# A change to a kernel

A Trainium2 kernel in Tile. Each change is traced through the code before it is run; then its result is given, and at the end why.

## The inputs

From the reference program:

~~~python
D_MODEL = 2048
BATCH = 1
SEQ = 256
DEPTH = 2
GRID_W = 64
POOL_WINDOWS = (2, 4, 8, 16)
POOL_GROUPS = 4
POOL_GROUP_W = D_MODEL // 16
POOL_W = POOL_GROUPS * POOL_GROUP_W
ATT_HEAD_DIM = 128
ATT_HEADS = (D_MODEL - POOL_W) // ATT_HEAD_DIM
ATT_KV_HEADS = 4
ATT_GROUP = ATT_HEADS // ATT_KV_HEADS
Q_W = ATT_HEADS * ATT_HEAD_DIM
KV_W = ATT_KV_HEADS * ATT_HEAD_DIM
Q_BLOCK = 128
ROPE_THETA = 10000.0
AB_IN_W = POOL_W + Q_W + 2 * KV_W
AB_OUT_W = POOL_W + Q_W
MLSTM_HEADS = 8
MLSTM_HEAD_DIM = D_MODEL // MLSTM_HEADS
MLSTM_W = MLSTM_HEADS * MLSTM_HEAD_DIM
MLSTM_CHUNK = 64
C_IN_W = 4 * MLSTM_W + 4 * MLSTM_HEADS
FORGET_BIAS = 3.0
D_FF = 5632
CONV_WIDTH = 3
NORM_EPS = 1e-6
kernel_name = "hybrid_pool_gqa_mlstm_convffn_encoder"
_drawn_inputs = setup_inputs
def setup_inputs(seed: int = 0) -> dict:
    key = jax.random.key(seed)
    ks = jax.random.split(key, 20)
    n_even = (DEPTH + 1) // 2
    n_odd = DEPTH // 2
    f32 = jnp.float32
    def dense(k, shape, fan_in):
        return jax.random.normal(k, shape, f32) * (fan_in ** -0.5)
    def gain(k, shape):
        return 1.0 + 0.02 * jax.random.normal(k, shape, f32)
    x = jax.random.normal(ks[0], (BATCH, SEQ, D_MODEL), f32)
    norm_mix = gain(ks[1], (DEPTH, D_MODEL))
    norm_ffn = gain(ks[2], (DEPTH, D_MODEL))
    w_in_ab = dense(ks[3], (n_even, D_MODEL, AB_IN_W), D_MODEL)
    pool_w = dense(ks[4], (n_even, POOL_GROUPS, POOL_GROUP_W, POOL_GROUP_W), POOL_GROUP_W)
    pool_scale = gain(ks[5], (n_even, POOL_W))
    q_norm = gain(ks[6], (n_even, ATT_HEAD_DIM))
    k_norm = gain(ks[7], (n_even, ATT_HEAD_DIM))
    w_out_ab = dense(ks[8], (n_even, AB_OUT_W, D_MODEL), AB_OUT_W)
    w_in_c = dense(ks[9], (n_odd, D_MODEL, C_IN_W), D_MODEL)
    gate_base = jnp.array([0.0, FORGET_BIAS, 0.0, FORGET_BIAS], f32)[None, :, None]
    b_gate_c = (gate_base + 0.1 * jax.random.normal(ks[10], (n_odd, 4, MLSTM_HEADS), f32)).reshape(
        n_odd, 4 * MLSTM_HEADS
    )
    h_norm_c = gain(ks[11], (n_odd, MLSTM_W))
    w_out_c = dense(ks[12], (n_odd, MLSTM_W, D_MODEL), MLSTM_W)
    w_up = dense(ks[13], (DEPTH, D_MODEL, 2 * D_FF), D_MODEL)
    conv_w = dense(ks[14], (DEPTH, CONV_WIDTH, 2 * D_FF), CONV_WIDTH)
    conv_b = 0.02 * jax.random.normal(ks[15], (DEPTH, 2 * D_FF), f32)
    w_down = dense(ks[16], (DEPTH, D_FF, D_MODEL), D_FF)
    return {
        "x": x,
        "norm_mix": norm_mix,
        "norm_ffn": norm_ffn,
        "w_in_ab": w_in_ab,
        "pool_w": pool_w,
        "pool_scale": pool_scale,
        "q_norm": q_norm,
        "k_norm": k_norm,
        "w_out_ab": w_out_ab,
        "w_in_c": w_in_c,
        "b_gate_c": b_gate_c,
        "h_norm_c": h_norm_c,
        "w_out_c": w_out_c,
        "w_up": w_up,
        "conv_w": conv_w,
        "conv_b": conv_b,
        "w_down": w_down,
    }
def setup_inputs(seed=0):
    import zlib
    import numpy as np
    out = dict(_drawn_inputs(seed))
    spreads = {}
    factors = {'pool_scale': 4.151,
     'q_norm': 8.0,
     'k_norm': 8.0,
     'h_norm_c': 23.05,
     'norm_ffn': 3.138,
     'conv_b': 3.208}
    for name, (base, spread) in spreads.items():
        noise = np.random.default_rng([zlib.crc32(name.encode()), seed]).standard_normal(out[name].shape)
        drawn = base * np.exp(spread * noise) if base else spread * noise
        out[name] = jnp.asarray(drawn.astype(out[name].dtype))
    for name, factor in factors.items():
        out[name] = (out[name] * factor).astype(out[name].dtype)
    return out
~~~

## The kernel

This version passes the check below.

~~~python
from contextlib import ExitStack
import numpy as np
import concourse.bass as bass
import concourse.tile as tile
from concourse import mybir
from concourse._compat import with_exitstack
F32 = mybir.dt.float32
F32R = mybir.dt.float32r
AF = mybir.ActivationFunctionType
ALU = mybir.AluOpType
AX = mybir.AxisListType
PSUM = bass.MemoryType.PSUM
P = 128
D = 2048
S = 256
KT = D // P
GRID_W = 64
THETA = 10000.0
EPS = 1e-6
HD = 128
HEADS = 12
KVH = 4
GROUP = HEADS // KVH
WINDOWS = (2, 4, 8, 16)
MH = 8
MD = 256
DFF = 5632
FT = DFF // P
FCH = [8, 8, 8, 8, 8, 4]
CH = 8
NEG = -1.0e30
ATT_PARTS = [[4 + h for h in range(8)], [0, 1, 2, 3], [4 + h for h in range(8, 12)]]
ML_PARTS = [list(range(12)), list(range(12, 16))]
C_GAIN = 0
C_ID = 64
C_ONE = C_ID + P
C_CONV = C_ONE + P
C_PSC = C_CONV + 2 * 88 * 4
C_HN = C_PSC + 4
NC_ALL = C_HN + 16
A_QN = 0
A_COS = A_QN + 512
A_PW = A_COS + 512
A_INV = A_PW + 512
NC_ATT = A_INV + 1024
M_MSK = 0
M_BG = M_MSK + 512
NC_ML = M_BG + 32
class Stream:
    def __init__(self, nc, wpool, spool, srcs, load_ahead, split_ahead):
        self.nc, self.wpool, self.spool, self.srcs = nc, wpool, spool, srcs
        self.la, self.sa = load_ahead, split_ahead
        self.w, self.hl = {}, {}
        self.n_load = self.n_split = self.at = 0
    def _load(self):
        i = self.n_load
        w = self.wpool.tile([P, CH * P], F32, tag="w", name=f"w{i}")
        self.nc.sync.dma_start(w, self.srcs[i])
        self.w[i] = w
        self.n_load += 1
    def _split(self):
        i = self.n_split
        w = self.w.pop(i)
        hl = self.spool.tile([P, 2, CH * P], F32R, tag="hl", name=f"hl{i}")
        self.nc.scalar.copy(hl[:, 0, :], w)
        self.nc.vector.tensor_sub(hl[:, 1, :], w, hl[:, 0, :].bitcast(F32))
        self.hl[i] = hl
        self.n_split += 1
    def ahead(self, i):
        n = len(self.srcs)
        while self.n_load < min(n, i + self.la + 1):
            if self.n_load >= self.n_split + self.la - self.sa + 1:
                self._split()
            self._load()
        while self.n_split < min(n, i + self.sa + 1):
            self._split()
    def next(self):
        i = self.at
        self.ahead(i)
        self.at += 1
        return self.hl.pop(i)
class Weave:
    def __init__(self):
        self.t, self.q = 0.0, []
    def add(self, gen, delay=0.0):
        e = [self.t + delay, gen]
        self.q.append(e)
        return e
    def _run(self, e):
        try:
            e[0] = self.t + next(e[1])
        except StopIteration:
            self.q.remove(e)
    def tick(self, dt):
        self.t += dt
        for e in self.q:
            if e[0] <= self.t:
                self._run(e)
                break
    def until(self, done):
        while self.q and not done():
            e = min(self.q, key=lambda e: e[0])
            self.t = max(self.t, e[0])
            self._run(e)
@with_exitstack
def trunk(ctx: ExitStack, tc: tile.TileContext, xT, call, catt, cml, wgate, weights, out):
    nc = tc.nc
    v, a, g, pe = nc.vector, nc.scalar, nc.gpsimd, nc.tensor
    def pool(name, bufs, **kw):
        return ctx.enter_context(tc.tile_pool(name=name, bufs=bufs, **kw))
    cp = pool("const", 1)
    xp = pool("xres", 1)
    actp = pool("act", 1)
    wp = pool("wraw", 6)
    sp = pool("wsplit", 4)
    smp = pool("small", 2)
    sm1 = pool("small1", 1)
    mmp = pool("mm", 2, space=PSUM)
    psp = pool("ps", 4, space=PSUM)
    cst = cp.tile([P, NC_ALL], F32, tag="call", name="cst")
    a.dma_start(cst[:, :C_CONV], call[:, :C_CONV])
    x = xp.tile([P, KT, S], F32, tag="x", name="x")
    st = Stream(nc, wp, sp, weights, 5, 2)
    for i in range(4):
        nc.sync.dma_start(x[:, 4 * i : 4 * i + 4, :], xT[:, 4 * i : 4 * i + 4, :])
        st.n_load < 3 and st._load()
    a.dma_start(cst[:, C_CONV:], call[:, C_CONV:])
    wv = Weave()
    ident = cst[:, C_ID : C_ID + P]
    ones = cst[:, C_ONE : C_ONE + P]
    def gain(n, k):
        c = C_GAIN + n * KT + k
        return cst[:, c : c + 1]
    def mm(out_, lhsT, rhs, start, stop):
        pe.matmul(out_, lhsT, rhs, start=start, stop=stop, skip_group_check=True)
    def rsqrt(ss, n, scale, name):
        t = smp.tile([P, n], F32, tag=f"rv{n}", name=f"rv_{name}")
        v.tensor_scalar(t, ss, scale, EPS, ALU.mult, ALU.add)
        y = smp.tile([P, n], F32, tag=f"ry{n}", name=f"ry_{name}")
        g.tensor_tensor(y, t, mhalf[:, :n], ALU.pow)
        e = smp.tile([P, n], F32, tag=f"re{n}", name=f"re_{name}")
        v.tensor_mul(e, y, y)
        v.tensor_mul(e, e, t)
        v.tensor_scalar(e, e, -0.5, 1.5, ALU.mult, ALU.add)
        v.tensor_mul(e, e, y)
        return e
    mhalf = cp.tile([P, 8], F32, tag="mhalf", name="mhalf")
    v.memset(mhalf, -0.5)
    class Norm:
        def __init__(self, n):
            self.n = n
            self.xx = actp.tile([P, KT, 2, S], F32R, tag="A", name=f"xx{n}")
            self.acc = sm1.tile([P, S], F32, tag="acc", name=f"acc{n}")
            self.done = 0
        def add(self, k, cnt):
            n = self.n
            for j in range(k, k + cnt):
                a.activation(self.xx[:, j, 0, :], x[:, j, :], AF.Copy, scale=gain(n, j))
                v.scalar_tensor_tensor(
                    self.xx[:, j, 1, :], x[:, j, :], gain(n, j),
                    self.xx[:, j, 0, :].bitcast(F32), ALU.mult, ALU.subtract)
                if self.done == 0:
                    a.activation(self.acc, x[:, j, :], AF.Square)
                else:
                    sq = smp.tile([P, S], F32, tag="sq", name=f"sq{n}_{j}")
                    a.activation(sq, x[:, j, :], AF.Square)
                    g.tensor_add(self.acc, self.acc, sq)
                self.done += 1
        def finish(self):
            n = self.n
            pt = psp.tile([P, 512], F32, tag="ps", name=f"nps{n}")
            for t in range(2):
                mm(pt[:, t : t + 1], self.acc[:, t * P : t * P + P], ones[:, 0:1], True, True)
            self.rcol = rsqrt(pt[:, 0:2], 2, 1.0 / D, f"n{n}")
            yield 2.5
            dg = smp.tile([P, 2, P], F32, tag="sq", name=f"dg{n}")
            for t in range(2):
                v.tensor_scalar_mul(dg[:, t, :], ident, self.rcol[:, t : t + 1])
            yield 1.0
            pr = psp.tile([P, 512], F32, tag="ps", name=f"npr{n}")
            mm(pr[:, 0:S], ones, dg.rearrange("p a b -> p (a b)"), True, True)
            self.R = sm1.tile([P, S], F32, tag="R", name=f"R{n}")
            v.tensor_copy(self.R, pr[:, 0:S])
        def finish_now(self):
            for _ in self.finish():
                pass
    def stat_group(act, kts, name):
        ps = mmp.tile([P, 2, 2, S], F32, tag="mm", name=name)
        stat_part(ps, act, kts, True, True)
        return ps
    def stat_part(ps, act, kts, first, last):
        n = len(kts)
        hl = None
        for i, k in enumerate(kts):
            if i % 4 == 0:
                hl = st.next()
            src = act(k)
            for m in range(2):
                c = ((i % 4) * 2 + m) * P
                mm(ps[:, m].rearrange("p a b -> p (a b)"), hl[:, 0, c : c + P],
                   src.rearrange("p a b -> p (a b)"), first and i == 0, False)
                mm(ps[:, m, 1, :], hl[:, 1, c : c + P], src[:, 0, :], False, last and i == n - 1)
            wv.tick(0.645)
    def mov_group(act, name):
        ps = mmp.tile([P, 2, 512], F32, tag="mm", name=name)
        hl = None
        for k in range(KT):
            if k % 2 == 0:
                hl = st.next()
            src = act(k)
            c = (k % 2) * 512
            for t in range(2):
                xh, xl = src[:, 0, t * P : t * P + P], src[:, 1, t * P : t * P + P]
                mm(ps[:, t, :], xh, hl[:, 0, c : c + 512], k == 0, False)
                mm(ps[:, t, :], xh, hl[:, 1, c : c + 512], False, False)
                mm(ps[:, t, :], xl, hl[:, 0, c : c + 512], False, k == KT - 1)
            wv.tick(1.29)
        return ps
    def gather(tp, ps, name):
        tb = tp.tile([P, 2, S], F32, tag="tb", name=f"tb_{name}")
        a.copy(tb, ps[:, :, 1, :])
        v.tensor_add(tb, ps[:, :, 0, :], tb)
        return tb
    def bc(ap, n):
        return ap.unsqueeze(1).to_broadcast([ap.shape[0], n, ap.shape[1]])
    def out_proj(cat, norm, tp, name, parts, ready):
        pss = [mmp.tile([P, 2, 2, S], F32, tag="mm", name=f"op{name}_{i}") for i in range(2)]
        for i, kts in enumerate(parts):
            ready(i)
            for ps in pss:
                stat_part(ps, cat, kts, i == 0, i == len(parts) - 1)
        for d2 in range(KT // 2):
            ps = pss[d2] if d2 < 2 else stat_group(cat, sum(parts, []), f"op{name}_{d2}")
            u = gather(tp, ps, f"op{name}_{d2}")
            xs = x[:, 2 * d2 : 2 * d2 + 2, :]
            g.tensor_add(xs, xs, u)
            norm.add(2 * d2, 2)
    def attention_layer(norm, nxt):
        with ExitStack() as es:
            def lp(name, bufs):
                return es.enter_context(tc.tile_pool(name=name, bufs=bufs, reuse_waits="tile"))
            kp, tp, t1p = lp("att_c", 1), lp("att_t", 2), lp("att_1", 1)
            kc = tp.tile([P, A_PW], F32, tag="rot", name="katt")
            a.dma_start(kc, catt[:, :A_PW])
            catb = [actp.tile([P, 8, 2, S], F32R, tag=f"B{i}", name=f"cat{i}") for i in range(2)]
            def cat(k):
                return catb[k // 8][:, k % 8]
            tab = kp.tile([P, 4, 2, P], F32, tag="tab", name="tab")
            for i in range(4):
                gn = kc[:, A_QN + i * P : A_QN + (i + 1) * P]
                tr = kc[:, A_COS + (i % 2) * 2 * P : A_COS + (i % 2 + 1) * 2 * P]
                g.tensor_mul(tab[:, i], tr.rearrange("p (t d) -> p t d", t=2), bc(gn, 2))
            def block(ps, ti, dst, name):
                rot = tp.tile([P, 2, 512], F32, tag="rot", name=f"rot_{name}")
                q0s, t2s = [], []
                for t in range(2):
                    q0 = tp.tile([P, 512], F32, tag="q0", name=f"q0_{name}{t}")
                    a.activation(q0, ps[:, t, :], AF.Copy, scale=norm.rcol[:, t : t + 1])
                    g.tensor_mul(rot[:, t, :].rearrange("p (h d) -> p h d", h=4),
                                 q0.rearrange("p (h d) -> p h d", h=4), bc(tab[:, ti, t], 4))
                    t2 = t1p.tile([P, 512], F32, tag=f"qt2{t}", name=f"qt2_{name}{t}")
                    q4 = q0.rearrange("p (h a b c) -> p h a b c", h=4, a=2, b=2)
                    o4 = t2.rearrange("p (h a b c) -> p h a b c", h=4, a=2, b=2)
                    gs = tab[:, ti + 1, t].rearrange("p (a b c) -> p a b c", a=2, b=2)
                    for b in range(2):
                        gb = gs[:, :, b, :].unsqueeze(1).to_broadcast([P, 4, 2, 32])
                        v.tensor_mul(o4[:, :, :, b, :], q4[:, :, :, 1 - b, :], gb)
                    q0s.append(q0)
                    t2s.append(t2)
                for t in range(2):
                    (g, v)[t].tensor_add(rot[:, t, :], rot[:, t, :], t2s[t])
                for t in range(2):
                    g.tensor_mul(q0s[t], q0s[t], q0s[t])
                yield 4.0
                ss = smp.tile([P, 8], F32, tag="qss", name=f"qss_{name}")
                def scales():
                    for t in range(2):
                        v.tensor_reduce(ss[:, 4 * t : 4 * t + 4], q0s[t].rearrange("p (h d) -> p h d", h=4),
                                        AX.X, ALU.add)
                    return rsqrt(ss, 8, 1.0 / HD, f"q{name}")
                rq = None
                if name == "k":
                    rq = scales()
                    yield 4.0
                    for t in range(2):
                        r4 = rot[:, t, :].rearrange("p (h d) -> p h d", h=4)
                        v.tensor_mul(r4, r4, rq[:, 4 * t : 4 * t + 4].unsqueeze(2).to_broadcast([P, 4, P]))
                    yield 2.5
                for h2 in range(2):
                    tr = psp.tile([P, 2, S], F32, tag="ps", name=f"tr_{name}{h2}")
                    for h in range(2):
                        for t in range(2):
                            c = (2 * h2 + h) * P
                            pe.transpose(tr[:, h, t * P : t * P + P], rot[:, t, c : c + P], ident)
                    d = dst(h2)
                    a.copy(d[:, 0], tr)
                    v.tensor_sub(d[:, 1], tr, d[:, 0].bitcast(F32))
                    if rq is None:
                        rq = scales()
                    yield 0.6
                return rq
            def head(h, qt, hh, kt, vt, rq):
                kv = h // GROUP
                sc = psp.tile([P, 2, S], F32, tag="ps", name=f"sc{h}")
                for t in range(2):
                    q_h = qt[:, 0, hh, t * P : t * P + P]
                    q_l = qt[:, 1, hh, t * P : t * P + P]
                    mm(sc[:, t, :], q_h, kt[:, 0, kv, :], t == 0, False)
                    mm(sc[:, t, :], q_h, kt[:, 1, kv, :], False, False)
                    mm(sc[:, t, :], q_l, kt[:, 0, kv, :], False, t == 1)
                mx = smp.tile([P, 2], F32, tag="mx", name=f"mx{h}")
                v.tensor_reduce(mx, sc, AX.X, ALU.max)
                sl = rq[:, :, h % 4]
                v.scalar_tensor_tensor(mx, mx, -1.0, sl, ALU.mult, ALU.mult)
                pr = tp.tile([P, 2, S], F32, tag="pr", name=f"pr{h}")
                sm = smp.tile([P, 2], F32, tag="sm", name=f"sm{h}")
                for t in range(2):
                    a.activation(pr[:, t, :], sc[:, t, :], AF.Exp, bias=mx[:, t : t + 1], scale=sl[:, t : t + 1],
                                 accum_out=sm[:, t : t + 1])
                v.reciprocal(sm, sm)
                for t in range(2):
                    a.activation(pr[:, t, :], pr[:, t, :], AF.Copy, scale=sm[:, t : t + 1])
                yield 5.0
                tr = psp.tile([P, 2, S], F32, tag="ps", name=f"ptr{h}")
                for s_ in range(2):
                    for t in range(2):
                        pe.transpose(tr[:, s_, t * P : t * P + P], pr[:, t, s_ * P : s_ * P + P], ident)
                pt = tp.tile([P, 2, 2, S], F32R, tag="pt", name=f"pt{h}")
                a.copy(pt[:, 0], tr)
                v.tensor_sub(pt[:, 1], tr, pt[:, 0].bitcast(F32))
                yield 3.5
                while "v" not in done:
                    yield 1.0
                ov = psp.tile([P, 2, S], F32, tag="ps", name=f"ov{h}")
                for s_ in range(2):
                    v_h = vt[:, 0, s_, kv * P : kv * P + P]
                    v_l = vt[:, 1, s_, kv * P : kv * P + P]
                    mm(ov[:, 0, :], v_h, pt[:, 0, s_, :], s_ == 0, False)
                    mm(ov[:, 0, :], v_h, pt[:, 1, s_, :], False, False)
                    mm(ov[:, 0, :], v_l, pt[:, 0, s_, :], False, s_ == 1)
                c = cat(4 + h)
                a.copy(c[:, 0, :], ov[:, 0, :])
                v.tensor_sub(c[:, 1, :], ov[:, 0, :], c[:, 0, :].bitcast(F32))
                done.add(h)
            def xx(k):
                return norm.xx[:, k]
            done = set()
            kt = kp.tile([P, 2, 4, S], F32R, tag="kt", name="kt")
            vt = kp.tile([P, 2, 2, 512], F32R, tag="vt", name="vt")
            def k_block(ps):
                fin = norm.finish()
                yield next(fin)
                yield from block(ps, 2, lambda h2: kt[:, :, 2 * h2 : 2 * h2 + 2, :], "k")
                yield from fin
            def q_block(ps, qb, gap):
                qt = [tp.tile([P, 2, 2, S], F32R, tag="qt", name=f"qt{qb}{i}") for i in range(2)]
                rq = yield from block(ps, 0, lambda h2: qt[h2], f"q{qb}")
                rs = smp.tile([P, 8], F32, tag="rs", name=f"rs{qb}")
                v.tensor_scalar_mul(rs, rq, HD ** -0.5)
                rs = rs.rearrange("p (t h) -> p t h", t=2)
                for hh in range(4):
                    wv.add(head(qb * 4 + hh, qt[hh // 2], hh % 2, kt, vt, rs), 1.0 + gap * hh)
            def pool_group(ps, g2):
                if g2 == 0:
                    pw = tp.tile([P, 4, P], F32, tag="rot", name="pw")
                    a.dma_start(pw.rearrange("p g d -> p (g d)"), catt[:, A_PW : A_PW + 512])
                    inv = tp.tile([P, 4, S], F32, tag="rot", name="inv")
                    a.dma_start(inv.rearrange("p g d -> p (g d)"), catt[:, A_INV:])
                    pool_c.extend((pw, inv))
                pw, inv = pool_c
                u = gather(tp, ps, f"pool{g2}")
                v.tensor_mul(u, u, bc(norm.R, 2))
                yield 0.6
                mss = []
                for j in range(2):
                    gi = 2 * g2 + j
                    w = WINDOWS[gi]
                    eng = (v, g)[gi == 2]
                    pad = tp.tile([P, S + 16], F32, tag="q0", name=f"pad{gi}")
                    g.memset(pad, 0.0)
                    g.tensor_copy(pad[:, 8 : 8 + S], u[:, j, :])
                    n, ln = 1, S + 16
                    cur = pad
                    while n < w:
                        nx = t1p.tile([P, S + 16], F32, tag=("w", f"qt2{j}")[n.bit_length() % 2],
                                      name=f"w{gi}_{n}")
                        ln -= n
                        eng.tensor_add(nx[:, :ln], cur[:, :ln], cur[:, n : n + ln])
                        cur, n = nx, 2 * n
                    o = 8 - w // 2
                    ms = tp.tile([P, S], F32, tag="pr", name=f"ms{gi}")
                    eng.tensor_mul(ms, cur[:, o : o + S], inv[:, gi])
                    eng.tensor_sub(ms, ms, u[:, j, :])
                    mss.append(ms)
                    yield 1.0
                yield 3.0
                py = psp.tile([P, 2, S], F32, tag="ps", name=f"py{g2}")
                for j in range(2):
                    gi = 2 * g2 + j
                    mm(py[:, j, :], pw[:, gi, :], mss[j], True, True)
                    ys = tp.tile([P, S], F32, tag="pr", name=f"ys{gi}")
                    a.activation(ys, py[:, j, :], AF.Copy, scale=cst[:, C_PSC + gi : C_PSC + gi + 1])
                    c = cat(gi)
                    a.copy(c[:, 0, :], ys)
                    v.tensor_sub(c[:, 1, :], ys, c[:, 0, :].bitcast(F32))
                done.add(f"pool{g2}")
            wv.add(k_block(mov_group(xx, "kproj")), 1.0)
            wv.add(q_block(mov_group(xx, "qproj0"), 0, 5.5))
            ps = mov_group(xx, "vproj")
            vf = tp.tile([P, 2, 512], F32, tag="rot", name="vf")
            for t in range(2):
                a.activation(vf[:, t, :], ps[:, t, :], AF.Copy, scale=norm.rcol[:, t : t + 1])
            a.copy(vt[:, 0], vf)
            v.tensor_sub(vt[:, 1], vf, vt[:, 0].bitcast(F32))
            done.add("v")
            for qb in (1, 2):
                wv.add(q_block(mov_group(xx, f"qproj{qb}"), qb, (5.5, 4.5)[qb - 1]))
            pool_c = []
            for g2 in range(2):
                wv.add(pool_group(stat_group(xx, list(range(KT)), f"pool{g2}"), g2))
            need = [set(range(8)), {"pool0", "pool1"}, set(range(8, 12))]
            def ready(i):
                wv.until(lambda: need[i] <= done)
            out_proj(cat, nxt, tp, "0", ATT_PARTS, ready)
    def mlstm_layer(norm, nxt):
        with ExitStack() as es:
            def lp(name, bufs):
                return es.enter_context(tc.tile_pool(name=name, bufs=bufs, reuse_waits="tile"))
            kp, tp, t1p = lp("ml_c", 1), lp("ml_t", 2), lp("ml_1", 1)
            kc = kp.tile([P, NC_ML], F32, tag="kc", name="kml")
            a.dma_start(kc, cml)
            wgf = t1p.tile([P, KT, 32], F32, tag="vf", name="wgf")
            a.dma_start(wgf, wgate)
            wg = t1p.tile([P, KT, 2, 32], F32R, tag="at", name="wg")
            a.copy(wg[:, :, 0, :], wgf)
            v.tensor_sub(wg[:, :, 1, :], wgf, wg[:, :, 0, :].bitcast(F32))
            identr = kp.tile([P, P], F32R, tag="identr", name="identr")
            a.copy(identr, ident)
            catb = [actp.tile([P, 8, 2, S], F32R, tag=f"B{i}", name=f"mcat{i}") for i in range(2)]
            def cat(k):
                return catb[k // 8][:, k % 8]
            def xx(k):
                return norm.xx[:, k]
            def gates():
                ps = psp.tile([P, 2, 2, 32], F32, tag="ps", name="gps")
                for k in range(KT):
                    src = norm.xx[:, k]
                    for t in range(2):
                        xh, xl = src[:, 0, t * P : t * P + P], src[:, 1, t * P : t * P + P]
                        first = k == 0 and t == 0
                        mm(ps[:, t].rearrange("p a b -> p (a b)"), xh,
                           wg[:, k].rearrange("p a b -> p (a b)"), first, False)
                        mm(ps[:, t, 1, :], xl, wg[:, k, 0, :], False, k == KT - 1)
                gb = kp.tile([P, 2, 32], F32, tag="gb", name="gb")
                a.copy(gb, ps[:, :, 1, :])
                v.tensor_add(gb, ps[:, :, 0, :], gb)
                gp = kp.tile([P, 2, 2, 40], F32, tag="gp", name="gp")
                v.memset(gp, 0.0)
                bg = kc[:, M_BG : M_BG + 32].rearrange("p (d i h) -> p d i h", d=2, i=2)
                for t in range(2):
                    g4 = gb[:, t, :].rearrange("p (d i h) -> p d i h", d=2, i=2)
                    for i in range(2):
                        for d in range(2):
                            v.scalar_tensor_tensor(
                                gp[:, t, i, d * 32 : d * 32 + 8], g4[:, d, i, :], norm.rcol[:, t : t + 1],
                                bg[:, d, i, :], ALU.mult, ALU.add)
                rows = psp.tile([P, 2, S], F32, tag="ps", name="rows")
                n = 0
                for i in range(2):
                    for t in range(2):
                        mm(rows[0:40, i, t * P : t * P + P], gp[:, t, i, :], ident, n == 0, n == 3)
                        n += 1
                Q = slice(0, 40)
                ra = t1p.tile([40, 4, S], F32, tag="vf", name="rows_a")
                rb = t1p.tile([40, 4, S], F32, tag="at", name="rows_b")
                la, le, ll, B, gg, M, E, on = (r[:, j, :] for r in (ra, rb) for j in range(4))
                f = rows[Q, 1, :]
                a.activation(la, f, AF.Abs)
                a.activation(le, la, AF.Exp, scale=-1.0)
                a.activation(le, le, AF.Ln, bias=1.0)
                v.scalar_tensor_tensor(ll, f, 0.0, le, ALU.min, ALU.subtract)
                v.memset(on, 1.0)
                v.memset(B, 0.0)
                v.memset(M, 0.0)
                v.tensor_tensor_scan(B[0:8], on[0:8], ll[0:8], 0.0, ALU.mult, ALU.add)
                v.tensor_tensor_scan(B[32:40, ::-1], on[32:40], ll[32:40, ::-1], 0.0, ALU.mult, ALU.add)
                v.tensor_sub(gg, rows[Q, 0, :], B)
                v.tensor_tensor_scan(M[0:8], gg[0:8], gg[0:8], 0.0, ALU.max, ALU.max)
                v.tensor_tensor_scan(M[32:40, ::-1], gg[32:40, ::-1], gg[32:40, ::-1], 0.0, ALU.max, ALU.max)
                v.tensor_add(E, B, M)
                a.activation(E, E, AF.Exp, scale=-1.0)
                gr = kp.tile([40, 2, S], F32R, tag="gr", name="gr")
                a.copy(gr[:, 0], gg)
                v.tensor_sub(gr[:, 1], gg, gr[:, 0].bitcast(F32))
                cols = psp.tile([P, 2, 2, 40], F32, tag="ps", name="cols")
                n = 0
                for j, src in enumerate((M, E)):
                    for t in range(2):
                        mm(cols[:, j, t, :], src[:, t * P : t * P + P], ident[0:40, 0:40], n == 0, n == 3)
                        n += 1
                mc = kp.tile([P, 2, 8, 2, 2], F32, tag="mc", name="mc")
                for j in range(2):
                    for t in range(2):
                        for d in range(2):
                            v.tensor_copy(mc[:, j, :, t, d], cols[:, j, t, d * 32 : d * 32 + 8])
                return gr, mc
            def scaled(ps, name, scale, hl):
                u = gather(tp, ps, name)
                v.scalar_tensor_tensor(u, u, scale, bc(norm.R, 2), ALU.mult, ALU.mult)
                if not hl:
                    return u
                r = tp.tile([P, 2, 2, S], F32R, tag=name[0] + "hl", name=f"hl_{name}")
                a.copy(r[:, 0], u)
                v.tensor_sub(r[:, 1], u, r[:, 0].bitcast(F32))
                return r
            blocks = [(0, 0, 0, P, 0), (0, 1, 0, S, P), (1, 0, 0, S, 3 * P), (1, 1, P, P, 5 * P)]
            low = kc[:, M_MSK + P : M_MSK + 2 * P]
            zlow = kc[:, M_MSK : M_MSK + 2 * P]
            upz = kc[:, M_MSK + 2 * P : M_MSK + 4 * P]
            up = kc[:, M_MSK + 2 * P : M_MSK + 3 * P]
            masks = [low, upz, zlow, up]
            def scores(h, q, kk, gr, mc):
                G = psp.tile([P, 2, S], F32, tag="ps", name=f"G{h}")
                for d in range(2):
                    r = d * 32 + h
                    sel = identr[0:40, r : r + 1].to_broadcast([40, P])
                    mm(G[:, d, :], sel, gr[:, 0], d == 0, False)
                    mm(G[:, d, :], sel, gr[:, 1], False, d == 1)
                arg = t1p.tile([P, 6 * P], F32, tag="arg", name=f"arg{h}")
                for (t, d, c, n, o), mk in zip(blocks, masks):
                    v.scalar_tensor_tensor(arg[:, o : o + n], G[:, d, c : c + n], mc[:, 0, h, t, d : d + 1],
                                           mk, ALU.subtract, ALU.min)
                a.activation(arg, arg, AF.Exp)
                qk = psp.tile([P, 2, S], F32, tag="ps", name=f"qk{h}")
                for t in range(2):
                    for e in range(2):
                        q_h, q_l = (q[:, i, e, t * P : t * P + P] for i in range(2))
                        mm(qk[:, t, :], q_h, kk[:, 0, e, :], t == 0 and e == 0, False)
                        mm(qk[:, t, :], q_h, kk[:, 1, e, :], False, False)
                        mm(qk[:, t, :], q_l, kk[:, 0, e, :], False, t == 1 and e == 1)
                den = smp.tile([P, 4], F32, tag="den", name=f"den{h}")
                for i, (t, d, c, n, o) in enumerate(blocks):
                    v.scalar_tensor_tensor(arg[:, o : o + n], qk[:, t, c : c + n], 1.0, arg[:, o : o + n],
                                           ALU.mult, ALU.mult, accum_out=den[:, i : i + 1])
                r = smp.tile([P, 4], F32, tag="denr", name=f"denr{h}")
                v.scalar_tensor_tensor(r, den, -1.0, den, ALU.mult, ALU.max)
                v.tensor_max(r, r, mc[:, 1, h].rearrange("p t d -> p (t d)"))
                v.reciprocal(r, r)
                A = t1p.tile([P, 2, S], F32, tag="Amat", name=f"A{h}")
                v.tensor_scalar_mul(A[:, 0, :], arg[:, P : 3 * P], r[:, 1:2])
                v.scalar_tensor_tensor(A[:, 0, 0:P], arg[:, 0:P], r[:, 0:1], A[:, 0, 0:P], ALU.mult, ALU.add)
                v.tensor_scalar_mul(A[:, 1, :], arg[:, 3 * P : 5 * P], r[:, 2:3])
                v.scalar_tensor_tensor(A[:, 1, P:S], arg[:, 5 * P : 6 * P], r[:, 3:4], A[:, 1, P:S],
                                       ALU.mult, ALU.add)
                tr = psp.tile([P, 2, S], F32, tag="ps", name=f"atr{h}")
                for s_ in range(2):
                    for t in range(2):
                        pe.transpose(tr[:, s_, t * P : t * P + P], A[:, t, s_ * P : s_ * P + P], ident)
                at = t1p.tile([P, 2, 2, S], F32R, tag="at", name=f"at{h}")
                a.copy(at[:, 0], tr)
                v.tensor_sub(at[:, 1], tr, at[:, 0].bitcast(F32))
                return at
            def values(h, at, vt, hh):
                av = psp.tile([P, 2, MD], F32, tag="ps", name=f"av{h}")
                for t in range(2):
                    for s_ in range(2):
                        a_h, a_l = (at[:, i, s_, t * P : t * P + P] for i in range(2))
                        vh, vl = (vt[:, i, s_, hh * MD : hh * MD + MD] for i in range(2))
                        mm(av[:, t, :], a_h, vh, t == 0 and s_ == 0, False)
                        mm(av[:, t, :], a_h, vl, False, False)
                        mm(av[:, t, :], a_l, vh, False, t == 1 and s_ == 1)
                ss = smp.tile([P, 2], F32, tag="hss", name=f"hss{h}")
                hn = t1p.tile([P, 2, MD], F32, tag="hn", name=f"hn{h}")
                for t in range(2):
                    a.activation(hn[:, t, :], av[:, t, :], AF.Square, accum_out=ss[:, t : t + 1])
                r = rsqrt(ss, 2, 1.0 / MD, f"h{h}")
                for t in range(2):
                    a.activation(hn[:, t, :], av[:, t, :], AF.Copy, scale=r[:, t : t + 1])
                return hn
            def gated(h, hn, og):
                tr = psp.tile([P, 2, S], F32, tag="ps", name=f"htr{h}")
                for e in range(2):
                    for t in range(2):
                        pe.transpose(tr[:, e, t * P : t * P + P], hn[:, t, e * P : e * P + P], ident)
                y = t1p.tile([P, 2, S], F32, tag="y", name=f"y{h}")
                for e in range(2):
                    c = C_HN + 2 * h + e
                    v.scalar_tensor_tensor(y[:, e, :], tr[:, e, :], cst[:, c : c + 1], og[:, e, :],
                                           ALU.mult, ALU.mult)
                dst = catb[h // 4][:, (2 * h) % 8 : (2 * h) % 8 + 2]
                a.copy(dst[:, :, 0, :], y)
                v.tensor_sub(dst[:, :, 1, :], y, dst[:, :, 0, :].bitcast(F32))
            gr = mc = None
            for hp in range(MH // 2):
                ps = mov_group(xx, f"mv{hp}")
                if hp == 0:
                    norm.finish_now()
                vf = t1p.tile([P, 2, 512], F32, tag="vf", name=f"mvf{hp}")
                for t in range(2):
                    a.activation(vf[:, t, :], ps[:, t, :], AF.Copy, scale=norm.rcol[:, t : t + 1])
                vt = t1p.tile([P, 2, 2, 512], F32R, tag="vt", name=f"mvt{hp}")
                a.copy(vt[:, 0], vf)
                v.tensor_sub(vt[:, 1], vf, vt[:, 0].bitcast(F32))
                if hp == 0:
                    gr, mc = gates()
                for hh in range(2):
                    h = 2 * hp + hh
                    q = scaled(stat_group(xx, list(range(KT)), f"mq{h}"), f"q{h}", MD ** -0.5, True)
                    kk = scaled(stat_group(xx, list(range(KT)), f"mk{h}"), f"k{h}", 1.0, True)
                    at = scores(h, q, kk, gr, mc)
                    hn = values(h, at, vt, hh)
                    o = scaled(stat_group(xx, list(range(KT)), f"mo{h}"), f"o{h}", 1.0, False)
                    og = t1p.tile([P, 2, S], F32, tag="og", name=f"og{h}")
                    a.activation(og, o, AF.Exp, scale=-1.0)
                    g.tensor_scalar_add(og, og, 1.0)
                    v.reciprocal(og, og)
                    gated(h, hn, og)
            out_proj(cat, nxt, tp, "1", ML_PARTS, lambda i: None)
    def ffn_layer(layer, norm, nxt):
        with ExitStack() as es:
            def lp(name, bufs):
                return es.enter_context(tc.tile_pool(name=name, bufs=bufs, reuse_waits="tile"))
            tp = lp(f"ff{layer}", 2)
            def cw(tl, j):
                c = C_CONV + layer * 88 * 4 + tl * 4 + j
                return cst[:, c : c + 1]
            def xx(k):
                return norm.xx[:, k]
            def up(f, gt, i):
                ps = stat_group(xx, list(range(KT)), f"up{layer}_{f}")
                if f == 0:
                    norm.finish_now()
                u = gather(tp, ps, f"up{layer}_{f}")
                g.tensor_mul(u, u, bc(norm.R, 2))
                y = tp.tile([P, 2, S], F32, tag="y", name=f"y{layer}_{f}")
                for j in range(2):
                    tl = f + j * FT
                    a.activation(y[:, j, :], u[:, j, :], AF.Identity, scale=cw(tl, 1), bias=cw(tl, 3))
                    v.scalar_tensor_tensor(y[:, j, 1:S], u[:, j, 0 : S - 1], cw(tl, 0), y[:, j, 1:S],
                                           ALU.mult, ALU.add)
                    v.scalar_tensor_tensor(y[:, j, 0 : S - 1], u[:, j, 1:S], cw(tl, 2), y[:, j, 0 : S - 1],
                                           ALU.mult, ALU.add)
                s_ = tp.tile([P, S], F32, tag="silu", name=f"s{layer}_{f}")
                a.activation(s_, y[:, 0, :], AF.Silu)
                v.tensor_mul(s_, s_, y[:, 1, :])
                a.copy(gt[:, i, 0, :], s_)
                v.tensor_sub(gt[:, i, 1, :], s_, gt[:, i, 0, :].bitcast(F32))
            def down_evac(u, d0, last):
                xs = x[:, d0 : d0 + 2, :]
                if last and nxt is None:
                    v.tensor_add(xs, xs, u)
                    nc.sync.dma_start(out[:, d0 : d0 + 2, :], xs)
                    return
                g.tensor_add(xs, xs, u)
                if last:
                    nxt.add(d0, 2)
            def down(c, gt, last):
                for d2 in range(KT // 2):
                    ps = stat_group(lambda k: gt[:, k], list(range(FCH[c])), f"dn{layer}_{c}_{d2}")
                    down_evac(gather(tp, ps, f"dn{layer}_{c}_{d2}"), 2 * d2, last)
            f, gts = 0, []
            for c, n in enumerate(FCH):
                gt = actp.tile([P, 8, 2, S], F32R, tag=f"B{c % 2}", name=f"g{layer}_{c}")
                gts.append(gt)
                for i in range(n):
                    up(f, gt, i)
                    f += 1
                if c:
                    down(c - 1, gts[c - 1], False)
            down(len(FCH) - 1, gts[-1], True)
    norms = [Norm(0)]
    norms[0].add(0, KT)
    norms.append(Norm(1))
    attention_layer(norms[0], norms[1])
    norms.append(Norm(2))
    ffn_layer(0, norms[1], norms[2])
    norms.append(Norm(3))
    mlstm_layer(norms[2], norms[3])
    ffn_layer(1, norms[3], None)
def _stat(w, kts):
    k = len(kts)
    t = w.reshape(k, P, 2, P)[:, :, :, :]
    return t.reshape(k // 4, 4, P, 2, P).transpose(0, 2, 1, 3, 4).reshape(k // 4, P, CH * P)
def _mov(w):
    return w.reshape(KT // 2, 2, P, 512).transpose(0, 2, 1, 3).reshape(KT // 2, P, CH * P)
def _out_chunks(w, parts):
    t = w.reshape(KT, P, D)
    def some(kts, c):
        return _stat(t[kts][:, :, c : c + 256].reshape(len(kts) * P, 256), kts)
    out = [some(kts, c) for kts in parts for c in (0, 256)]
    return np.concatenate(out + [some(sum(parts, []), c) for c in range(512, D, 256)])
def _att_chunks(w_in, w_out):
    pool_w, q_w = 512, HEADS * HD
    cols = [pool_w + q_w, pool_w, pool_w + q_w + 512, pool_w + 512, pool_w + 1024]
    a = [_mov(w_in[:, c : c + 512]) for c in cols]
    a += [_stat(w_in[:, c : c + 256], range(KT)) for c in (0, 256)]
    return np.concatenate(a), _out_chunks(w_out, ATT_PARTS)
def _ml_chunks(w_in, w_out):
    a = []
    for hp in range(MH // 2):
        a.append(_mov(w_in[:, 2 * D + hp * 512 : 2 * D + hp * 512 + 512]))
        for h in (2 * hp, 2 * hp + 1):
            for part in (0, 1, 3):
                c = part * D + h * MD
                a.append(_stat(w_in[:, c : c + 256], range(KT)))
    return np.concatenate(a), _out_chunks(w_out, ML_PARTS)
def _up_chunks(w):
    t = w.reshape(KT // 4, 4, P, 2, FT, P)
    return np.ascontiguousarray(t.transpose(4, 0, 2, 1, 3, 5)).reshape(FT * (KT // 4), P, CH * P)
def _down_chunks(w):
    out, k0 = [], 0
    for n in FCH:
        rows = w[k0 * P : (k0 + n) * P]
        out += [_stat(rows[:, c : c + 256], range(n)) for c in range(0, D, 256)]
        k0 += n
    return np.concatenate(out)
def _ffn_order():
    seq, u, d = [], 0, 0
    for c, n in enumerate(FCH):
        seq += [("u", u + i) for i in range(4 * n)]
        u += 4 * n
        if c:
            m = FCH[c - 1] // 4 * 8
            seq += [("d", d + i) for i in range(m)]
            d += m
    m = FCH[-1] // 4 * 8
    seq += [("d", d + i) for i in range(m)]
    return seq
def _constants():
    rows = S // GRID_W
    row = np.repeat(np.arange(rows), GRID_W).astype(np.float32)
    col = np.tile(np.arange(GRID_W), rows).astype(np.float32)
    half = HD // 2
    inv = (1.0 / (np.float32(THETA) ** (np.arange(0, half, 2, dtype=np.float32) / np.float32(half)))).astype(np.float32)
    ar, ac = row[:, None] * inv[None, :], col[:, None] * inv[None, :]
    ang = np.concatenate([ar, ar, ac, ac], axis=-1).astype(np.float32)
    cos, sin = np.cos(ang), np.sin(ang)
    sign = np.tile(np.repeat(np.array([-1.0, 1.0], np.float32), 32), 2)
    sin = sin * sign[None, :]
    cs = np.stack([cos.reshape(2, P, HD), sin.reshape(2, P, HD)])
    cs = cs.transpose(2, 0, 1, 3).reshape(P, 512).astype(np.float32)
    t = np.arange(S)
    cnt = np.stack([np.clip(t + w // 2, 0, S) - np.clip(t - w // 2, 0, S) for w in WINDOWS])
    invc = np.broadcast_to((np.float32(1.0) / cnt.astype(np.float32)).reshape(1, -1), (P, 4 * S))
    i = np.arange(P)
    low = np.where(i[None, :] <= i[:, None], 0.0, NEG).astype(np.float32)
    up = np.where(i[None, :] >= i[:, None], 0.0, NEG).astype(np.float32)
    z = np.zeros((P, P), np.float32)
    masks = np.concatenate([z, low, up, z], axis=1)
    return cs, invc, masks
def kernel(**inputs):
    import concourse.bacc as _bacc
    from concourse.bass_utils import run_bass_kernel_spmd as _run
    f32 = np.float32
    i = {k: np.ascontiguousarray(val) for k, val in inputs.items()}
    cs, invc, masks = _constants()
    def per_part(vec):
        return vec.reshape(-1, P).T
    gains = np.concatenate(
        [per_part(i[n][l]) for l in range(2) for n in ("norm_mix", "norm_ffn")], axis=1)
    conv = []
    for l in range(2):
        parts = [per_part(i["conv_w"][l, j]) for j in range(3)] + [per_part(i["conv_b"][l])]
        conv.append(np.stack(parts, axis=2).reshape(P, 88 * 4))
    call = np.concatenate(
        [gains, np.eye(P, dtype=f32), np.ones((P, P), f32)] + conv
        + [per_part(i["pool_scale"][0]), per_part(i["h_norm_c"][0])], axis=1)
    assert call.shape[1] == NC_ALL
    def rolled(vec):
        return vec.reshape(2, 2, 32)[:, ::-1].reshape(HD)
    def rep(vec):
        return np.broadcast_to(vec.reshape(1, -1), (P, vec.size))
    qn, kn = i["q_norm"][0], i["k_norm"][0]
    catt = np.concatenate(
        [rep(qn), rep(rolled(qn)), rep(kn), rep(rolled(kn)), cs,
         i["pool_w"][0].transpose(1, 0, 2).reshape(P, 512), invc], axis=1)
    assert catt.shape[1] == NC_ATT
    cml = np.concatenate([masks, rep(i["b_gate_c"][0])], axis=1)
    wgate = i["w_in_c"][0][:, 4 * D :].reshape(KT, P, 32).transpose(1, 0, 2)
    a_in, a_out = _att_chunks(i["w_in_ab"][0], i["w_out_ab"][0])
    m_in, m_out = _ml_chunks(i["w_in_c"][0], i["w_out_c"][0])
    arrays = {
        "xT": i["x"][0].T.reshape(KT, P, S).transpose(1, 0, 2),
        "call": call, "catt": catt, "cml": cml, "wgate": wgate,
        "a_in": a_in, "a_out": a_out, "m_in": m_in, "m_out": m_out,
    }
    for l in range(2):
        arrays[f"up{l}"] = _up_chunks(i["w_up"][l])
        arrays[f"dn{l}"] = _down_chunks(i["w_down"][l])
    arrays = {k: np.ascontiguousarray(val) for k, val in arrays.items()}
    nc = _bacc.Bacc("TRN2", target_bir_lowering=False, num_devices=1)
    t = {k: nc.dram_tensor(f"in_{k}", val.shape, F32, kind="ExternalInput").ap() for k, val in arrays.items()}
    o = nc.dram_tensor("out", (P, KT, S), F32, kind="ExternalOutput").ap()
    def chunks(name):
        return [t[name][j] for j in range(arrays[name].shape[0])]
    def ffn(l):
        u, d = chunks(f"up{l}"), chunks(f"dn{l}")
        return [(u if w == "u" else d)[j] for w, j in _ffn_order()]
    weights = chunks("a_in") + chunks("a_out") + ffn(0) + chunks("m_in") + chunks("m_out") + ffn(1)
    with tile.TileContext(nc, schedule_with_timeline_sim=True) as tc:
        trunk(tc, t["xT"], t["call"], t["catt"], t["cml"], t["wgate"], weights, o)
    r = _run(nc, [{f"in_{k}": val for k, val in arrays.items()}], core_ids=[0])
    y = r.results[0]["out"]
    return np.ascontiguousarray(y.transpose(1, 0, 2).reshape(D, S).T).reshape(1, S, D)
~~~

## The check

Each version is built for the chip and then run in the instruction-level simulator with its race detector on. The run must end, and the outputs must be finite and agree with the reference within bounds. A version can fail by a data race, a semaphore race, a deadlock, NaN or inf, wrong values, a read of memory that it has not written, or a refusal by the build. The simulator fills memory that was never written with NaN and refuses most reads of bytes that still belong to an earlier tile. Tile gives a tile its slot at its first write; tiles of one tag take their slots in the order in which the code first writes them, while other ready work may be reordered; a deadlock over slots is found when the kernel is built. The race detector takes semaphore waits and drains, with what follows from them, as order. Queue order serves between TensorE's matmuls and transposes, except in the row-tile case below; on another engine it does not order a compute instruction's write after an earlier compute instruction's read, whatever the distance. It also counts as data races, when nothing orders them, two engines on one PSUM bank and 32-partition quadrant, reads included; two matmuls from different row tiles of one tiling mode into one bank and quadrant; and two Pool instructions in which different Q7 cores both read or both write the same 16 partitions, the cores being counted from each operand's start partition. A wait on an engine's compute instruction covers its earlier compute instructions. Most reads of SBUF or PSUM bytes last written under another tensor's name are refused, padding included.

## Change 1, to the kernel above

~~~diff
--- before.py
+++ after.py
@@ -82,10 +82,15 @@
 class Weave:
     def __init__(self):
         self.t, self.q = 0.0, []
+        self.free = {"pr": 2, "pt": 2, "qt": 2}
     def add(self, gen, delay=0.0):
         e = [self.t + delay, gen]
         self.q.append(e)
         return e
+    def take(self, tag):
+        while not self.free[tag]:
+            yield 0.3
+        self.free[tag] -= 1
     def _run(self, e):
         try:
             e[0] = self.t + next(e[1])
@@ -287,6 +292,8 @@
                         v.tensor_mul(r4, r4, rq[:, 4 * t : 4 * t + 4].unsqueeze(2).to_broadcast([P, 4, P]))
                     yield 2.5
                 for h2 in range(2):
+                    if name != "k":
+                        yield from wv.take("qt")
                     tr = psp.tile([P, 2, S], F32, tag="ps", name=f"tr_{name}{h2}")
                     for h in range(2):
                         for t in range(2):
@@ -300,6 +307,7 @@
                     yield 0.6
                 return rq
             def head(h, qt, hh, kt, vt, rq):
+                yield from wv.take("pr")
                 kv = h // GROUP
                 sc = psp.tile([P, 2, S], F32, tag="ps", name=f"sc{h}")
                 for t in range(2):
@@ -320,7 +328,11 @@
                 v.reciprocal(sm, sm)
                 for t in range(2):
                     a.activation(pr[:, t, :], pr[:, t, :], AF.Copy, scale=sm[:, t : t + 1])
+                if h % 2:
+                    wv.free["qt"] += 1
                 yield 5.0
+                yield from wv.take("pt")
+                wv.free["pr"] += 1
                 tr = psp.tile([P, 2, S], F32, tag="ps", name=f"ptr{h}")
                 for s_ in range(2):
                     for t in range(2):
@@ -331,6 +343,7 @@
                 yield 3.5
                 while "v" not in done:
                     yield 1.0
+                wv.free["pt"] += 1
                 ov = psp.tile([P, 2, S], F32, tag="ps", name=f"ov{h}")
                 for s_ in range(2):
                     v_h = vt[:, 0, s_, kv * P : kv * P + P]
@@ -353,8 +366,11 @@
                 yield from block(ps, 2, lambda h2: kt[:, :, 2 * h2 : 2 * h2 + 2, :], "k")
                 yield from fin
             def q_block(ps, qb, gap):
-                qt = [tp.tile([P, 2, 2, S], F32R, tag="qt", name=f"qt{qb}{i}") for i in range(2)]
-                rq = yield from block(ps, 0, lambda h2: qt[h2], f"q{qb}")
+                qt = []
+                def dst(i):
+                    qt.append(tp.tile([P, 2, 2, S], F32R, tag="qt", name=f"qt{qb}{i}"))
+                    return qt[i]
+                rq = yield from block(ps, 0, dst, f"q{qb}")
                 rs = smp.tile([P, 8], F32, tag="rs", name=f"rs{qb}")
                 v.tensor_scalar_mul(rs, rq, HD ** -0.5)
                 rs = rs.rearrange("p (t h) -> p t h", t=2)
@@ -388,7 +404,7 @@
                         eng.tensor_add(nx[:, :ln], cur[:, :ln], cur[:, n : n + ln])
                         cur, n = nx, 2 * n
                     o = 8 - w // 2
-                    ms = tp.tile([P, S], F32, tag="pr", name=f"ms{gi}")
+                    ms = pad[:, :S]
                     eng.tensor_mul(ms, cur[:, o : o + S], inv[:, gi])
                     eng.tensor_sub(ms, ms, u[:, j, :])
                     mss.append(ms)
@@ -398,12 +414,13 @@
                 for j in range(2):
                     gi = 2 * g2 + j
                     mm(py[:, j, :], pw[:, gi, :], mss[j], True, True)
-                    ys = tp.tile([P, S], F32, tag="pr", name=f"ys{gi}")
+                    ys = mss[j]
                     a.activation(ys, py[:, j, :], AF.Copy, scale=cst[:, C_PSC + gi : C_PSC + gi + 1])
                     c = cat(gi)
                     a.copy(c[:, 0, :], ys)
                     v.tensor_sub(c[:, 1, :], ys, c[:, 0, :].bitcast(F32))
                 done.add(f"pool{g2}")
+            ms_ = es.enter_context(tc.manual_schedule(engines={mybir.EngineType.PE}))
             wv.add(k_block(mov_group(xx, "kproj")), 1.0)
             wv.add(q_block(mov_group(xx, "qproj0"), 0, 5.5))
             ps = mov_group(xx, "vproj")
~~~

### Trace

1. The diff, hunk by hunk.
- `Weave.free` and `take`: Python counters for tags "pr", "pt", "qt", 2 each, equal to `bufs` of `att_t`. No instruction.
- `block`: `take("qt")` before each `tr_{name}{h2}` tile of a q block.
- `head`: `take("pr")` before `sc`; "qt" returned by odd heads; `take("pt")` then "pr" returned before `ptr`; "pt" returned before `ov`.
- `q_block`: `qt` tiles made lazily in `dst`.
- `pool_group`: `ms` becomes `pad[:, :S]` (tag "q0"); `ys` becomes `mss[j]`. Both leave tag "pr".
- `tc.manual_schedule(engines={PE})` over the projections, the heads and `out_proj`. Its body is not printed; by its name TensorE keeps the traced order.

2. Can the counters loop for ever in Python? `take` yields 0.3, so other generators run. A q block holding no "qt" waits on odd heads of the previous block, and those heads were added at the end of their own block. A head waiting on "pr" waits on a head that needs "pt", and "pt" holders wait only on `"v" in done`, set in the main flow before any `until`. Six "qt" takes meet six odd heads. `until` picks the smallest time, and each run pushes that entry later, so no entry starves. The chain ends.

3. Aliasing of `ms`. For gi=0, w=2: n=1, `bit_length() % 2` = 1, so `nx` has tag "qt20"; ln=271; the loop ends with `cur` = `nx`. For gi=3, w=16: n=1,2,4,8 give qt21, w, qt21, w. `cur` is never `pad` after the loop, so `eng.tensor_mul(ms, cur[:, o : o + S], inv[:, gi])` has no overlap between input and output. Only the first add reads `pad`, and Tile tracks that read before the write on the same tile. `ms` is fully written over columns 0:256 under the name `pad{gi}`. With o = 7, 6, 4, 0 and ln = 271, 269, 265, 257, o+256 is 263, 262, 260, 256, inside ln.

4. Aliasing of `ys`. `mm(py[:, j, :], pw[:, gi, :], mss[j], True, True)` reads it, then ScalarE writes it from `py[:, j]`. That write depends on the same matmul through PSUM. j=1 uses the other pad. Dtypes stay F32 in SBUF. Values are unchanged.

5. The lifetime of `pad` is now longer. Tag "q0" has 2 slots, and both pads of a group stay live until the `py` matmuls, across `yield 1.0`, `yield 1.0`, `yield 3.0`. Question: is a later "q0" tile written while its slot's release sits behind it?

6. Timeline. Each `mov_group` advances 16×1.29 = 20.64, each full `stat_group` 16×0.645 = 10.32. kproj ends at 20.64, qproj0 41.28, vproj 61.92, qproj1 82.56, qproj2 103.2, pool0 113.52, pool1 123.84. q block 2 writes its `q0` tiles at about 103.8 and reads them last in `scales()` after `take("qt")` for h2=0. Heads 4-7 are added near 88.5 with delays 1, 6.5, 12, 17.5, so head 5 returns "qt" near 95 and head 7 near 106. Block 2 resumes near 107.8 with both free and ends near 109.5. Its `q0` reads are traced before `pad0`.

7. pool_group(0) starts at the first tick of the pool1 projection, near 114.2. Its segments run near 114.8 (gi=0), 116.1 (gi=1, `yield 1.0`), 117.4 (`yield 3.0`), and about 120.6 (`py0`), with slips of a tick for heads 9 and 10. `py0` is traced before 123.84, when pool_group(1) is added. So `pad2` and `pad3` wait on `pad0` and `pad1`, whose last uses come earlier in the trace. This suspicion closes on the timeline.

8. The "mm" tag, 2 slots, under fixed TensorE order. kproj takes slot A, qproj0 slot B. `k_block` runs `next(fin)` at a tick of qproj0, then `block` reads `ps` of kproj at about 25. vproj needs A, whose readers are traced earlier. They need `rcol`, from the `nps0` matmuls, also earlier on PE. qproj1 needs B, read near 42.6. qproj2 needs A, read by `vf`. pool0 needs B, read near 83.9. pool1 needs A (qproj2), read near 103.8. Each release precedes the claim.

9. `out_proj`. `pss[0]` needs the slot of pool0, gathered near 114.2. `pss[1]` needs the slot of pool1, freed only by `gather(tp, ps, "pool1")` in the first segment of pool_group(1). `ready(0)` needs heads 0-7; head 7 began near 106 and ends near 116, so `until` returns at once without running anything. `stat_part(pss[0], …)` has 8 ticks. The gather is due at 123.84 and runs at a tick inside it. `tick` runs one due entry in queue order, and heads 10 and 11 stand earlier, but each yields 3.5 to 5.0, so the gather runs within a few ticks. It precedes the first write of `pss[1]`. It needs "tb": the `tb` of pool0 was last read at gi=1, and the second slot is free.

10. The "rot" tag, 2 slots: katt, rot_k, rot_q0, vf, rot_q1, rot_q2, pw, inv. `vf` needs the slot of rot_k, released by transposes traced near 37. rot_q1 needs rot_q0, rot_q2 needs `vf`, `pw` needs rot_q1 and `inv` needs rot_q2, whose transposes are near 108-109. All are earlier in the trace.

11. The "ps" tag, 4 slots. Each `sc`, `ptr`, `ov`, `tr`, `py` tile is written and read within one segment, with no yield in between, since the takes stand before the tile. `nps0` is also read in its own segment, by `rsqrt`. Releases need only earlier work.

12. "pr", "pt", "qt" against the counters. "pr" is returned just before the transposes that read it, in the same segment, so the next `pr` write is traced after them. "pt" is returned just before the `ov` matmuls, same segment. Do returned counts match the slots? Heads start in order: head 1 returns after `sc1`, with `sc0` earlier, and qt{qb}0 has no reader after those two. In block 0, heads added near 48.5 start at 49.5, 55, 60.5, 66; head 0 holds "pt" until "v" at 61.92, and head 1 takes the second near 60. Head 2 takes "pt" near 66, after head 0 has returned it.

13. Small tags. "rs" has 2 slots: rs2 near 109 follows the last read of rs0 by head 3. "re8": the k result is read in its block before the q1 result claims the slot. "sq": `dg0` is read by the `npr0` matmul one segment later, traced near 40.

14. Weight stream. `hl` splits are traced two chunks ahead with 4 slots, and for a slot wait only on earlier matmuls. Every claim found waits on work earlier in trace order, so the traced order is itself a feasible schedule.

15. PSUM banks. In `py` (one bank) the j=1 matmul follows the ScalarE read of j=0; Tile serialises two engines on one bank of a tensor, as in `ov` and `tr`. Each matmul is a closed group, so the cleared bits cost nothing. Whether `manual_schedule` keeps semaphores and accepts this argument is not printed, and the Trainium skill does not say.

16. Weighing. No fault follows from the printed lines. The riskiest new access is the write of `pad2` and `pad3` into "q0" slots held until `py0`, closed by `py0` being traced during the pool1 projection, before `wv.add(pool_group(…, 1))`. The residual risk is a slot deadlock if ScalarE, VectorE or GpSimd are reordered against the fixed TensorE order. The forecast is a pass.

Verdict before the run: it passes the check (chance of passing: 66 in 100).

### Result

The version passed the check.

## Why change 1 passed

A near version deadlocked:

~~~text
DeadlockException: Deadlock detected!
Tile ms1_1524 (needed by I-1525, InstTensorTensor from kernel.py::392) is waiting for a slot of tag 'pr' of pool 'att_t' (bufs=2); all of that tag's slots are held by ms0_1501, pr8_1455.
If the tiles on a line above must be live at the same time, raise bufs= for their tag or give some of them another tag.
  line 800, in kernel: with tile.TileContext(nc, linearize=True) as tc:
~~~

From that version to this one (the hunks that bear on the fault; 4 others are left out):

~~~diff
--- before.py
+++ after.py
@@ -301,4 +308,5 @@
                 return rq
             def head(h, qt, hh, kt, vt, rq):
+                yield from wv.take("pr")
                 kv = h // GROUP
                 sc = psp.tile([P, 2, S], F32, tag="ps", name=f"sc{h}")
@@ -321,5 +329,9 @@
                 for t in range(2):
                     a.activation(pr[:, t, :], pr[:, t, :], AF.Copy, scale=sm[:, t : t + 1])
+                if h % 2:
+                    wv.free["qt"] += 1
                 yield 5.0
+                yield from wv.take("pt")
+                wv.free["pr"] += 1
                 tr = psp.tile([P, 2, S], F32, tag="ps", name=f"ptr{h}")
                 for s_ in range(2):
@@ -389,5 +405,5 @@
                         cur, n = nx, 2 * n
                     o = 8 - w // 2
-                    ms = tp.tile([P, S], F32, tag="pr", name=f"ms{gi}")
+                    ms = pad[:, :S]
                     eng.tensor_mul(ms, cur[:, o : o + S], inv[:, gi])
                     eng.tensor_sub(ms, ms, u[:, j, :])
@@ -399,5 +415,5 @@
                     gi = 2 * g2 + j
                     mm(py[:, j, :], pw[:, gi, :], mss[j], True, True)
-                    ys = tp.tile([P, S], F32, tag="pr", name=f"ys{gi}")
+                    ys = mss[j]
                     a.activation(ys, py[:, j, :], AF.Copy, scale=cst[:, C_PSC + gi : C_PSC + gi + 1])
                     c = cat(gi)
@@ -405,4 +421,5 @@
                     v.tensor_sub(c[:, 1, :], ys, c[:, 0, :].bitcast(F32))
                 done.add(f"pool{g2}")
+            ms_ = es.enter_context(tc.manual_schedule(engines={mybir.EngineType.PE}))
             wv.add(k_block(mov_group(xx, "kproj")), 1.0)
             wv.add(q_block(mov_group(xx, "qproj0"), 0, 5.5))
@@ -798,5 +815,5 @@
         return [(u if w == "u" else d)[j] for w, j in _ffn_order()]
     weights = chunks("a_in") + chunks("a_out") + ffn(0) + chunks("m_in") + chunks("m_out") + ffn(1)
-    with tile.TileContext(nc, linearize=True) as tc:
+    with tile.TileContext(nc, schedule_with_timeline_sim=True) as tc:
         trunk(tc, t["xT"], t["call"], t["catt"], t["cml"], t["wgate"], weights, o)
     r = _run(nc, [{f"in_{k}": val for k, val in arrays.items()}], core_ids=[0])
~~~

The rule comes from the message and Tile's slot handling. A tile's first write needs a free slot of its tag, so in a fixed order, when all of that tag's slots are held, some holder's last use must come earlier.

The near version is the kernel before the change, built with `linearize=True`. Recounted on `Weave` time, `pr8` is written at 113.52, `ms0` at 115.455 and `ms1` at 116.745. That makes three "pr" tiles for `bufs=2`. `pr8` is freed by head 8's transposes at 119.325 and `ms0` by the `py0` matmul at 121.26, both after `ms1`. This matches "held by ms0_1501, pr8_1455". The same `tag="pr"` lines passed under `schedule_with_timeline_sim=True`, likely because ready work such as those transposes could move ahead.

The change removes the overcommitment. `ms = pad[:, :S]` and `ys = mss[j]` leave "pr" to the heads. `wv.take("pr")` caps the heads at two, with the count returned just before the transposes that read `pr`.

The exposed place is now "q0", where both pads live until `py0`. Block 2's `scales()` reads its `q0` tiles at 110.295, before `pad0`. `py0` at 121.26 precedes `pool_group` 1, added at 123.84.

The body of `manual_schedule` is not printed. This version under `linearize=True` is not run, and neither is a chip run.

The trace in hindsight. Steps 7 and 12 decided it: every "q0" and "pr" claim follows its release. The orders hold, but several times are false.
- Step 6: "added near 88.5" is 91.59; head 5 "near 95" is 99.33; "head 7 near 106" (also step 9) is 109.65; `q0` "about 103.8" (also step 8) is 105.135. Block 2 resumes at 110.295, not "near 107.8", and ends at 111.585, not "near 109.5".
- Step 7: "slips… for heads 9 and 10"; head 7 causes the slip, at 114.81. The segments given as 114.8, 116.1, 117.4 and 120.6 run at 115.455, 116.745, 118.035 and 121.26 (`py0`).
- Step 9: "ends near 116" is 118.68.
- Step 10: "108-109" is 110.295 and 110.94; the last transposes of `rot_k` are at 38.70, not "near 37".
- Step 12: "near 48.5" is 50.31; head 1 takes "pt" at 64.50, not "near 60"; head 2 at 70.95, not "near 66".
- Step 13: `rs2` "near 109" is 111.585.

Steps 1 and 15 rested on the unprinted `manual_schedule`. The pass settles that doubt and step 16's reordering doubt for this build.

To carry over. When a change fixes the traced order of interleaved generators or moves a tile onto another tag, count the live tiles of each tag at every first write in trace order against `bufs`. Where all of that tag's slots are held, confirm that some holder's last use is traced before that write.
